# A change to a kernel

A Trainium2 kernel in raw Bass. Each change is traced through the code before it is run; then its result is given, and at the end why.

## The inputs

From the reference program:

~~~python
D_MODEL = 1024
BATCH = 1
SEQ = 512
DEPTH = 2
DEC_BATCH = 8
DEC_SEQ = 8
PAST_LEN = 4096
PAGE_SIZE = 128
CONV_WIDTH = 512
CONV_K = 3
RET_HEADS = 4
RET_DK = 128
RET_DV = 256
RET_QK_WIDTH = RET_HEADS * RET_DK
RET_V_WIDTH = RET_HEADS * RET_DV
RET_CHUNK = 128
MEM_LEN = 256
MEM_HEADS = 4
MEM_HEAD_DIM = 128
MEM_WIDTH = MEM_HEADS * MEM_HEAD_DIM
N_BRANCH = 3
D_FF = 4 * D_MODEL
ROPE_BASE = 10000.0
LN_EPS = 1e-5
GN_EPS = 1e-6
DEEPNORM_ALPHA = (2 * DEPTH) ** 0.25
DEEPNORM_BETA = (8 * DEPTH) ** -0.25
SPLITS = (CONV_WIDTH, CONV_WIDTH, CONV_WIDTH, RET_QK_WIDTH, RET_QK_WIDTH,
          RET_V_WIDTH, RET_V_WIDTH, MEM_WIDTH, N_BRANCH * D_MODEL)
IN_WIDTH = sum(SPLITS)
kernel_name = "hybrid_conv_retention_memory_deepnorm_step"
_drawn_inputs = setup_inputs
def setup_inputs(seed: int = 0) -> dict:
    key = jax.random.key(seed)
    ks = jax.random.split(key, 24)
    f32 = jnp.float32
    nrm = lambda k, shape, scale: jax.random.normal(k, shape, f32) * scale
    return {
        "x_prompt": nrm(ks[0], (BATCH, SEQ, D_MODEL), 1.0),
        "x_sample": nrm(ks[1], (DEC_BATCH, DEC_SEQ, D_MODEL), 1.0),
        "cache_mem_k": nrm(ks[2], (DEPTH, DEC_BATCH, MEM_LEN, MEM_HEADS, MEM_HEAD_DIM), 1.0),
        "cache_mem_v": nrm(ks[3], (DEPTH, DEC_BATCH, MEM_LEN, MEM_HEADS, MEM_HEAD_DIM), 1.0),
        "state_conv": nrm(ks[4], (DEPTH, DEC_BATCH, CONV_K - 1, CONV_WIDTH), 1.0),
        "state_ret": nrm(ks[5], (DEPTH, DEC_BATCH, RET_HEADS, RET_DK, RET_DV), RET_DK ** -0.5),
        "mem_prompt": nrm(ks[6], (BATCH, MEM_LEN, D_MODEL), 1.0),
        "w_in": nrm(ks[7], (DEPTH, D_MODEL, IN_WIDTH), D_MODEL ** -0.5),
        "b_gate": nrm(ks[8], (DEPTH, N_BRANCH * D_MODEL), 0.02),
        "conv_w": nrm(ks[9], (DEPTH, CONV_K, CONV_WIDTH), CONV_K ** -0.5),
        "ret_gn_g": 1.0 + nrm(ks[10], (DEPTH, RET_V_WIDTH), 0.02),
        "w_conv_out": nrm(ks[11], (DEPTH, CONV_WIDTH, D_MODEL), CONV_WIDTH ** -0.5),
        "w_ret_out": nrm(ks[12], (DEPTH, RET_V_WIDTH, D_MODEL), RET_V_WIDTH ** -0.5),
        "w_mem_out": nrm(ks[13], (DEPTH, MEM_WIDTH, D_MODEL), MEM_WIDTH ** -0.5),
        "w_out": nrm(ks[14], (DEPTH, D_MODEL, D_MODEL), DEEPNORM_BETA * D_MODEL ** -0.5),
        "w_mem_kv": nrm(ks[15], (DEPTH, D_MODEL, 2 * MEM_WIDTH), D_MODEL ** -0.5),
        "ln1_g": 1.0 + nrm(ks[16], (DEPTH, D_MODEL), 0.02),
        "ln1_b": nrm(ks[17], (DEPTH, D_MODEL), 0.02),
        "w_up": nrm(ks[18], (DEPTH, D_MODEL, D_FF), D_MODEL ** -0.5),
        "w_down": nrm(ks[19], (DEPTH, D_FF, D_MODEL), DEEPNORM_BETA * D_FF ** -0.5),
        "ln2_g": 1.0 + nrm(ks[20], (DEPTH, D_MODEL), 0.02),
        "ln2_b": nrm(ks[21], (DEPTH, D_MODEL), 0.02),
    }
def setup_inputs(seed=0):
    import zlib
    import numpy as np
    out = dict(_drawn_inputs(seed))
    spreads = {}
    factors = {'b_gate': 8.0, 'ret_gn_g': 8.0}
    for name, (base, spread) in spreads.items():
        noise = np.random.default_rng([zlib.crc32(name.encode()), seed]).standard_normal(out[name].shape)
        drawn = base * np.exp(spread * noise) if base else spread * noise
        out[name] = __import__('jax').numpy.asarray(drawn.astype(out[name].dtype))
    for name, factor in factors.items():
        out[name] = (out[name] * factor).astype(out[name].dtype)
    return out
~~~

## The kernel

This version passes the check below. Parts that the changes do not touch are left out, as marked.

~~~python
import numpy as np
import concourse.bass as bass
from concourse import mybir
F32 = mybir.dt.float32
F32R = mybir.dt.float32r
ALU = mybir.AluOpType
ACT = mybir.ActivationFunctionType
AX = mybir.AxisListType
DEPTH = 2
D = 1024
SEQ, NB, TS = 512, 8, 8
NS = NB * TS
N = NS + SEQ
HALF = N // 2
P = 128
KT = D // P
# ... lines 17 to 26 left out
PAD = NB * (TS + 2) + SEQ + 2
C_CB, C_CC, C_CH, C_RQ, C_MQ, C_GATE = 0, 512, 1024, 1536, 4608, 5120
T_RQK, T_RV, T_RG, T_RO, T_KV, T_MQ, T_CC, T_CH, T_CB = 0, 8, 16, 24, 40, 48, 52, 56, 60
T_AM, T_WO, T_FF, TILES = 64, 96, 104, 168
STATE_RING = 6
SEVEN = ((0, 0), (1, 0), (None, 1), (None, 2), (1, 1), (None, 3), (None, 4))
GRP = NB // 2
GT = GRP * TS
KV_RING = 5
SHIFT_TILES = 2
# ... lines 37 to 43 stand in the diff
K_QDP = K_DMS + H * NS
K_QDS = K_QDP + H * P
# ... lines 46 to 53 stand in the diff
for _c in range(NCH):
    SIDE[0] += [("sc", _c), ("kv", _c)]
# ... lines 56 to 74 left out
def layers(nc, xT, memT, kT_cache, v_cache, conv_state, ret_state, w_in, w_conv_out, w_ret_out,
# ... lines 76 to 78 left out
    def place(name, shape, dt, offset=None):
        size = 4 * int(np.prod(shape[1:]))
        if offset is None:
            offset, at[0] = at[0], at[0] + (size + 31) // 32 * 32
        return nc.alloc_sbuf_tensor_at(name, shape, dt, offset=offset)
    def here():
        return at[0]
    stage = place("stage", [P, 2, KT, 2 * P], F32)
    w_hi = place("w_hi", [P, RING, PIECE], F32R)
    w_lo = place("w_lo", [P, RING, PIECE], F32R)
    x_hi = place("x_hi", [P, KT, N], F32R)
    x_lo = place("x_lo", [P, KT, N], F32R)
    a_bhi = here()
    b_hi = place("b_hi", [P, KT, N], F32R)
    a_blo = here()
    b_lo = place("b_lo", [P, KT, N], F32R)
# ... lines 95 to 105 left out
    S = place("S", [P, H, DV], F32, a_r + 8192)
    on = place("on", [P, H, DV], F32, a_r + 12288)
    prod = place("prod", [P, 512], F32, a_r + 16384)
    a_g = here()
# ... lines 110 to 115 left out
    def c_at(name, shape, dt, first):
        return place(name, shape, dt, a_c + 4 * first)
# ... lines 118 to 149 left out
    s_raw = place("s_raw", [P, 4, HALF], F32, a_g)
    part = place("part", [P, 4, HALF], F32, a_g + 4 * 4 * HALF)
    relu_odd = place("relu_odd", [P, 2, N], F32, a_g + 4 * 8 * HALF)
    shift = c_at("shift", [P, N], F32, 9728)
    racc, dacc, sqacc, var = (place(n, [P, N], F32, a_g + 4 * N * i)
# ... lines 155 to 163 stand in the diff
    nb = place("nb", [P, 2, H], F32)
    rs = place("rs", [P, 2, H], F32)
# ... lines 166 to 176 left out
    def const3(first, a, b, p=P):
# ... lines 178 to 187 left out
    gp = nc.alloc_psum_tensor("gp", [P, 4, 512], F32)
    qb = nc.alloc_psum_tensor("qb", [P, 4, 512], F32)
    def pair(par):
        return gp[:, 2 * par:2 * par + 2, 0:HALF]
    COLS = (slice(0, HALF), slice(HALF, N))
    def halves(ap):
        return ap.rearrange("p (a b) -> p a b", a=2)
    sem = nc.alloc_semaphore
    split_done = sem("split_done")
    tile_done = sem("tile_done")
    pair_free = [sem(f"pair_free{i}") for i in range(2)]
    stage_full = [sem(f"stage_full{i}") for i in range(2)]
    hi_done = sem("hi_done")
# ... lines 201 to 204 left out
    table_in, vec_in, hist_in, mem_in = (sem(n) for n in ("table_in", "vec_in", "hist_in", "mem_in"))
    x_in = [[sem(f"x_in{h}_{p}") for p in range(KT // 2)] for h in range(2)]
    x_cast = [sem(f"x_cast{h}") for h in range(2)]
    rope_in = sem("rope_in")
# ... lines 209 to 254 left out
    s_made, s_high, s_split = sem("s_made"), sem("s_high"), sem("s_split")
    b12_in, t_made, t_high, t_split = sem("b12_in"), sem("t_made"), sem("t_high"), sem("t_split")
# ... lines 257 to 262 stand in the diff
        eng.wait_ge(side_full[bank], use(l, bank, tag))
    def drained(eng, l, bank, tag):
# ... lines 265 to 272 stand in the diff
        return sq[:, k % 2, COLS[h]]
    def seven_slot(w, n):
        return w[:, n // 2, n % 2 * 4 * P:(n % 2 + 1) * 4 * P].rearrange("p (k c) -> p k c", k=4)
    def value_rows(w, s, k):
        return w[:, s, k * 4 * P:(k + 1) * 4 * P]
    def value_bank(j, t):
# ... lines 279 to 294 stand in the diff
        return (relu, relu_odd)[p % 2]
# ... lines 296 to 298 left out
    def _(sp):
        def load(l, t, half, src, after=None):
            sp.wait_ge(split_done, l * TILES + (t + 2 if after is None else after))
            rows = src.shape[0] * src.shape[1] // P
            sp.dma_start(stage[:, half, 0:rows, :], src.rearrange("l (k p) c -> p (l k) c", p=P)).then_inc(stage_full[half], 16)
        def four(l, t, w, col, rows=slice(0, D), after=None):
            for i in range(2):
                load(l, t + 2 * i, i, w[bass.ds(l, 1), rows, bass.ds(col + i * 2 * P, 2 * P)], after)
        def value_loads(l, t, col):
            for s in range(RING):
                sp.wait_ge(split_done, l * TILES + t + (4 if t == T_RV else s + 1))
                for half in range(2):
                    src = w_in[bass.ds(l, 1), bass.ds(2 * s * P, 2 * P), bass.ds(col + half * 2 * P, 2 * P)]
# ... lines 312 to 353 left out
        for h in range(2):
            for k in range(KT):
                sp.wait_ge(y_ready[h], k + 1)
                sp.dma_start(yT[k * P:(k + 1) * P, COLS[h]], y[:, k, COLS[h]]).then_inc(y_out, 16)
        sp.wait_ge(y_out, 32 * KT)
        sp.wait_ge(km_out, 32 * DEPTH)
        sp.wait_ge(st_out, 16 * DEPTH)
        sp.wait_ge(tail_out, 16 * DEPTH)
        for i in range(STATE_RING):
            sp.wait_ge(s_out_done[i], 16 * state_loads(i) * DEPTH)
# ... lines 364 to 372 stand in the diff
                    pool.wait_ge(prod_done, 7 * behind[1] + min(2 * s + 2, 7))
                    if s == 1:
                        for i in (1, 0):
                            hidden_low(l, behind[0], 2, i)
                if s % 2 == 0 and not high_made:
                    pool.wait_ge(stage_full[s // 2], l * (TILES * 4) + first * 4 + 16)
                pool.sem_inc(split_begun, 1)
                nk = rows[s // 2]
                raw = stage[:, s // 2, 0:nk, (s % 2) * P:(s % 2 + 1) * P]
                hi, lo = (w[:, s, 0:nk * P].rearrange("p (k c) -> p k c", k=nk) for w in (w_hi, w_lo))
                if not high_made:
                    nc.gpsimd.tensor_scalar(hi, raw, 1.0, 1.0, ALU.mult, ALU.mult).then_inc(hi_done, 1)
                pool.wait_ge(hi_done, n + s + 1)
                for k in range(0, nk, 2):
                    ins = nc.gpsimd.tensor_tensor(lo[:, k:k + 2, :], raw[:, k:k + 2, :],
                                                  hi[:, k:k + 2, :].bitcast(F32), ALU.subtract)
                ins.then_inc(split_done, 1)
        def split_rows(l, first):
            n = l * TILES + first
            for s in range(RING):
                pool.wait_ge(tile_done, n + s + 1)
                pool.wait_ge(value_in[s], l * 64 + (first - T_RV) * 8 + 32)
                for k in range(2):
                    hi, lo = (value_rows(w, s, k).rearrange("p (a c) -> p a c", a=2) for w in (w_hi, w_lo))
                    raw = stage[:, :, 2 * s + k, :]
                    ins = nc.gpsimd.tensor_scalar(hi, raw, 1.0, 1.0, ALU.mult, ALU.mult)
                ins.then_inc(hi_done, 1)
                pool.wait_ge(hi_done, n + s + 1)
                for k in range(2):
                    hi, lo = (value_rows(w, s, k).rearrange("p (a c) -> p a c", a=2) for w in (w_hi, w_lo))
                    raw = stage[:, :, 2 * s + k, :]
                    for half in range(2):
                        ins = nc.gpsimd.tensor_tensor(lo[:, half, :], raw[:, half, :], hi[:, half, :].bitcast(F32),
                                                      ALU.subtract)
# ... lines 407 to 416 stand in the diff
                ins = nc.gpsimd.tensor_tensor(lo[:, k:k + 2, :], raw[:, k:k + 2, :], hi[:, k:k + 2, :].bitcast(F32),
# ... lines 418 to 426 stand in the diff
                split_rows(l, T_RV + j * RING)
            with pool.Fori(0, (T_KV - T_RG) // RING) as it:
# ... lines 429 to 440 left out
            for g in range(1, 4):
                for p in range(4):
# ... lines 443 to 445 left out
                    raw_low(l, g, p, 1)
# ... lines 447 to 458 stand in the diff
            pool.wait_ge(first_hi, q + 1)
            for k in (q % 4 * 2, q % 4 * 2 + 1):
                hi, lo = (w[:, q // 4 * 2:q // 4 * 2 + 2, k * P:(k + 1) * P] for w in (w_hi, w_lo))
# ... lines 462 to 464 left out
            if q % 4 == 3:
                pool.wait_ge(first_split, q + 1)
                pool.sem_inc(stage_full[q // 4], 16)
                pool.sem_inc(hi_done, 2)
# ... lines 469 to 472 left out
        for k in range(LAST_BY_POOL, KT):
            nc.gpsimd.tensor_tensor(r[:, k, COLS[1]], r[:, k, COLS[1]], racc[:, COLS[1]],
                                    ALU.subtract).then_inc(last_centred, 1)
    @block.tensor
    def _(pe):
        mm = nc.tensor.matmul
        pe.sem_inc(tile_done, RING)
        def turns(ks, by_half):
# ... lines 481 to 487 stand in the diff
            for at, (k, n, half) in enumerate(order):
# ... lines 489 to 495 stand in the diff
            last.then_inc(tile_done, 1)
        def half_product(l, t, part):
            i = t % 2
            if part == 0:
                pe.wait_ge(split_done, l * TILES + t + 1 + RING)
# ... lines 501 to 566 left out
        def tiles_of(buf, first=None):
# ... lines 568 to 579 left out
        def average(bank, rows, start=True, stop=True):
# ... lines 581 to 583 left out
        def norm_shift(l, x):
            pe.wait_ge(shift_sum, l * 2 + x + 1)
            for h in range(2):
                take(l, h, ("shift", x))
                average(h, racc[:, COLS[h]])
# ... lines 589 to 616 left out
        for l in range(DEPTH):
# ... lines 618 to 720 left out
            def sample_states(step, hp):
# ... lines 722 to 726 left out
                for h in (2 * hp, 2 * hp + 1):
                    for g in range(2):
                        rows = slice(g * GT, (g + 1) * GT)
# ... lines 730 to 733 left out
            def sample_turned():
                drained(pe, l, 2, ("o", "s"))
                take(l, 2, ("ot", "s"))
# ... lines 737 to 743 stand in the diff
            pe.wait_ge(v_ready, l * 5 + 5)
# ... lines 745 to 941 left out
            for i in range(4):
                product(l, T_WO + i, (T_WO + i) // 2, i, *M,
# ... lines 944 to 956 stand in the diff
                        for m, (w, x) in enumerate(((w_hi, hi), (w_hi, lo), (w_lo, hi))):
                            last = mm(gp[:, bank, 0:HALF], seven_slot(w, n)[:, k, :], x[k], start=(start and k == m == 0),
                                      stop=(k == 3 and m == 2), **({} if start else {"skip_group_check": True}))
                    last.then_inc(prod_done, 1)
                pe.wait_ge(raw_split, 3 * q + 1)
                pe.wait_ge(pair_free[0], l * (TILES // 2) + half_t + 1)
                one(0, a, rows_of(0, 0), True)
# ... lines 964 to 984 stand in the diff
                if first:
                    four_a(l, T_FF, ks_between=lambda: norm_stats(l, 0, 1))
                    four_b(l, T_FF, relu_a)
                    for i in range(4, 8):
                        product(l, T_FF + i, (T_FF + i) // 2, i, *X)
# ... lines 990 to 1000 stand in the diff
            for g in range(1, 4):
# ... lines 1002 to 1005 left out
    def _(act):
        act_fn = nc.scalar.activation
        for p in range(KT // 2):
            rows = slice(2 * p * P, (2 * p + 2) * P)
# ... lines 1010 to 1032 left out
        for l in range(DEPTH):
# ... lines 1034 to 1367 left out
            for j in range(4):
                tile_is_done(act, l, T_FF + j)
                act.wait_ge(hidden_a, l * 4 + j + 1)
                act_fn(relu4[:, j, :], gp[:, j, 0:HALF], ACT.Relu).then_inc(relu_in, 1)
                act.wait_ge(relu_in, l * 8 + j + 1)
                act.sem_inc(pair_free[j // 2], 1)
# ... lines 1374 to 1377 left out
            def sums_high(k):
                act.wait_ge(s_made, l * 4 + k + 1)
# ... lines 1380 to 1445 stand in the diff
        vec_ = nc.vector
        steps = [0]
# ... lines 1448 to 1460 left out
        for h in range(2):
            for k in range(KT):
                dve.wait_ge(x_cast[h], k + 1)
                vec_.tensor_tensor(x_lo[:, k, COLS[h]], r[:, k, COLS[h]], x_hi[:, k, COLS[h]].bitcast(F32),
                                   ALU.subtract).then_inc(x_ready[h], 1)
        dve.wait_ge(rope_in, 16)
        for h in range(2):
            dve.wait_ge(x_ready[h], 8)
        for l in range(DEPTH):
            dve.sem_clear(dve_step)
            steps[0] = 0
            def rotate(dst, pair_of, cols):
                link(vec_.tensor_tensor(pair_of[:, 0], pair_of[:, 0], table_sb[:, K_COS + cols.start:K_COS + cols.stop],
                                        ALU.mult))
# ... lines 1475 to 1480 stand in the diff
            for j in range(4):
                dve.wait_ge(rot_in, l * 8 + j + 1)
                rotate(qT[:, j], rot4[:, j], COLS[1]).then_inc(rot_done, 1)
            for i in range(4, 8):
                dve.wait_ge(rot_in, l * 8 + i + 1)
                rotate(kT[:, i - 4], rot[:, i % 2], slice(0, N)).then_inc(rot_done, 1)
# ... lines 1487 to 1561 left out
            def new_state(step, hp):
                for g in range(2):
                    filled(dve, l, g, ("kvs", 2 * step + hp))
                    for h in (2 * hp, 2 * hp + 1):
                        s = s_in(2 * step + g)[:, h, :]
                        ins = vec_.scalar_tensor_tensor(s, s, G_TS[h], qb[:, g, (h % 2) * DV:(h % 2 + 1) * DV],
                                                        ALU.mult, ALU.add)
# ... lines 1569 to 1575 stand in the diff
            group_norm(0, H)
# ... lines 1577 to 1803 left out
                def low(h, k):
                    if not last:
                        dve.wait_ge(xh_in[h], n * 8 + k + 1)
                        vec_.scalar_tensor_tensor(x_lo[:, k, COLS[h]], r[:, k, COLS[h]], vcol(b + k),
                                                  x_hi[:, k, COLS[h]].bitcast(F32), ALU.add,
                                                  ALU.subtract).then_inc(x_ready[h], 1)
# ... lines 1810 to 1899 left out
            def hidden(i, t, cols):
                link(vec_.tensor_tensor(t, t, t, ALU.mult))
                link(vec_.tensor_copy(b_hi[:, i, cols], t))
# ... lines 1903 to 1909 stand in the diff
                    ins = vec_.tensor_tensor(x_sum[:, i, :], x_hi[:, 4 * i + k, :].bitcast(F32),
                                             x_lo[:, 4 * i + k, :].bitcast(F32), ALU.add)
# ... lines 1912 to 1916 left out
                vec_.tensor_tensor(s_raw[:, 3, :], a12, s_raw[:, 1, :], ALU.subtract).then_inc(s_made, 1)
            def row_sums_low(k):
                dve.wait_ge(s_high, l * 4 + k + 1)
# ... lines 1920 to 1959 stand in the diff
            def up_projection(g):
                for p in range(4):
                    more = p < 3
# ... lines 1963 to 1976 left out
                    quarter_out(g, p, 3)
# ... lines 1978 to 1986 stand in the diff
                dve.wait_ge(relu_a, l * 4 + j + 1)
                hidden(j, relu4[:, j, :], COLS[0]).then_inc(hidden_a, 1)
            for j in range(4):
                dve.wait_ge(relu_in, l * 8 + j + 1)
                hidden(j, relu4[:, j, :], COLS[1]).then_inc(hid_ready, 1)
            for i in range(4, 8):
                dve.wait_ge(relu_in, l * 8 + i + 1)
                hidden(i, relu[:, i % 2, :], slice(0, N)).then_inc(hid_ready, 1)
            dve.wait_ge(r_ready, l * 8 + 8)
# ... lines 1996 to 2017 stand in the diff
                    dve.wait_ge(x_ready[h], l * 16 + 24)
# ... lines 2019 to 2053 left out
    ins = {
        "xT": c(np.concatenate([a["x_sample"].reshape(NS, D), a["x_prompt"].reshape(SEQ, D)]).T),
        "memT": c(a["mem_prompt"].reshape(ML, D).T),
        "kT_cache": c(a["cache_mem_k"].transpose(0, 1, 4, 3, 2).reshape(DEPTH, NB, P, H * ML)),
        "v_cache": c(a["cache_mem_v"].reshape(DEPTH, NB, ML, CW)),
        "conv_state": c(a["state_conv"].reshape(DEPTH, NB, 2, 4, P).transpose(0, 4, 3, 1, 2).reshape(DEPTH, P, 64)),
# ... lines 2060 to 2062 left out
        ins[w] = c(a[w])
# ... lines 2064 to 2082 left out
~~~

## The check

Each version is built for the chip and then run in the instruction-level simulator with its race detector on. The run must end, and the outputs must be finite and agree with the reference within bounds. A version can fail by a data race, a semaphore race, a deadlock, NaN or inf, wrong values, a read of memory that it has not written, or a refusal by the build. The simulator fills memory that was never written with NaN and refuses most reads of bytes that still belong to an earlier tile.

## Change 1, to the kernel above

~~~diff
--- before.py
+++ after.py
@@ -37,7 +37,8 @@
 LAST_BY_POOL = 3
 RING = 4
 PIECE = KT * P
-K_COS = 0
+K_MEAN = 0
+K_COS = K_MEAN + P
 K_SIN = K_COS + N
 K_DMP = K_SIN + N
 K_DMS = K_DMP + H * P
@@ -46,8 +47,7 @@
 K_KDP = K_QDS + H * NS
 K_KDS = K_KDP + H
 K_ID = K_KDS + H * GRP
-K_MEAN = K_ID + P
-K_ALL = K_MEAN + P
+K_ALL = K_ID + P
 V_BG, V_GN, V_CONV, V_LG1, V_LB1, V_LG2, V_LB2 = 0, 24, 32, 44, 52, 60, 68
 V_ALL = 76
 SIDE = [[("v", 0)], [("v", 1)], [("v", 1)], [("v", 1)]]
@@ -155,9 +155,16 @@
                               for i, n in enumerate(("racc", "dacc", "sqacc", "var")))
     sq_more = place("sq_more", [P, HALF], F32, a_g + 16 * N)
     sq = place("sq", [P, 2, N], F32, a_g + 20 * N)
+    a_table = here() + 4 * K_COS
     table_sb = place("table_sb", [P, K_ALL], F32)
+    tmp = place("tmp", [P, 2, N], F32)
+    place("h_rest", [P, 1192], F32)
+    h_four = place("h_four", [P, 4, 4, HALF], F32R, a_table)
+    h_more = place("h_more", [P, 2, HALF], F32R, a_table + 4 * 16 * HALF)
+    assert a_table + 4 * 18 * HALF <= here()
+    h_sum = c_at("h_sum", [P, 4, HALF], F32R, 2 * N + 32 * HALF)
+    h_end = place("h_end", [P, 2, HALF], F32R, a_g + 4 * 12 * HALF)
     vec = place("vec", [P, V_ALL], F32)
-    tmp = place("tmp", [P, 2, N], F32)
     hist = place("hist", [P, H, NB, 2], F32)
     tail = place("tail", [P, H, 2 * (NB + 1)], F32)
     mx = place("mx", [P, 2, H], F32)
@@ -257,6 +264,8 @@
     raw_high, raw_split = sem("raw_high"), sem("raw_split")
     prod_done, part_in, quarter_made = sem("prod_done"), sem("part_in"), sem("quarter_made")
     act_made, act_high = sem("act_made"), sem("act_high")
+    h_pool, h_dve, h_high, h_split = sem("h_pool"), sem("h_dve"), sem("h_high"), sem("h_split")
+    down_part, down_added = sem("down_part"), sem("down_added")
     hid_ready = sem("hid_ready")
     km_out, st_out, tail_out, y_out = sem("km_out"), sem("st_out"), sem("tail_out"), sem("y_out")
     def filled(eng, l, bank, tag):
@@ -265,8 +274,32 @@
         eng.wait_ge(side_free[bank], use(l, bank, tag) + 1)
     def tile_is_done(eng, l, t):
         eng.wait_ge(tile_done, l * TILES + t + 1 + RING)
-    def pair_no(l, g, p):
+    def up_no(l, g, p):
         return (l * 3 + g - 1) * 4 + p
+    def down_no(l, g, p):
+        return (l * 2 + g - 1) * 3 + p - 1
+    def hidden_no(l, g, p):
+        return (l * 2 + g - 1) * 4 + p
+    def pair_no(l, g, p, down=False):
+        return l * 18 + 7 * (g - 1) + (p + 3 if down else p)
+    def first_tile(g, p, down=False):
+        return T_FF + 16 * g + (8 if down else 0) + 2 * p
+    def other_bank(g, p, down=False):
+        return (0, 3)[(p + (1 if down else 0) + (1 if g == 2 else 0)) % 2]
+    def plain_banks(g, m):
+        if g == 2:
+            return slice(1, 4, 2) if m % 2 == 0 else slice(0, 3, 2)
+        return slice(2 * (m % 2), 2 * (m % 2) + 2)
+    def high_sums(k):
+        return x_hi[:, 0:4, COLS[1]] if k == 3 else h_four[:, k, :, :]
+    def low_sums(k):
+        if k == 3:
+            return ((0, h_more[:, :, :]), (2, h_end[:, :, :]))
+        return ((0, (h_four[:, 3, :, :], h_sum[:, :, :], x_lo[:, 0:4, COLS[1]])[k]),)
+    def low_sum(k, i):
+        if k == 3:
+            return (h_more if i < 2 else h_end)[:, i % 2, :]
+        return low_sums(k)[0][1][:, i, :]
     def square_of(h, k):
         if h == 1 and k >= 6:
             return var[:, COLS[1]] if k == 6 else sq_more[:, :]
@@ -279,16 +312,17 @@
         if j == 0:
             return gp[:, t - 1, :] if t else qb[:, 0, :]
         return (gp[:, 3, :], qb[:, 2, :], qb[:, 3, :], qb[:, 1, :], gp[:, 2, :])[t]
-    def quarter(p, k_half, column):
-        return stage[:, p % 2, 4 * k_half:4 * k_half + 4, column * P:(column + 1) * P]
-    def pair_landed(eng, l, g, p):
-        t = T_FF + 16 * g + 2 * p
+    def quarter(p, k_half, column, down=False):
+        rows = slice(k_half, KT, 2) if down else slice(4 * k_half, 4 * k_half + 4)
+        return stage[:, p % 2, rows, column * P:(column + 1) * P]
+    def pair_landed(eng, l, g, p, down=False):
+        t = first_tile(g, p, down)
         eng.wait_ge(stage_full[p % 2], l * (TILES * 4) + (t - t % 4) * 4 + 16)
-    def seven_free(eng, l, g, p, n):
-        if p == 0:
-            tile_is_done(eng, l, T_FF + 16 * g - 4 + n // 2)
+    def seven_free(eng, l, g, p, n, down=False):
+        if (down and p == 1 and n < 4) or (not down and p == 0 and g == 1):
+            tile_is_done(eng, l, first_tile(g, p, down) - (2 if down else 4) + n // 2)
         else:
-            eng.wait_ge(prod_done, 7 * pair_no(l, g, p - 1) + n + 1)
+            eng.wait_ge(prod_done, 7 * (pair_no(l, g, p, down) - 1) + n + 1)
     def t_sum(i):
         return qb[:, i, :].rearrange("p (k c) -> p k c", k=4)
     def relu_of(p):
@@ -364,9 +398,9 @@
     @block.gpsimd
     def _(pool):
         pool.sem_inc(split_done, RING)
-        def split_four(l, first, rows=(KT, KT), high_made=False, behind=None):
+        def split_four(l, first, rows=(KT, KT), high_made=False, behind=None, slots=RING):
             n = l * TILES + first
-            for s in range(RING):
+            for s in range(slots):
                 if behind is None:
                     pool.wait_ge(tile_done, n + s + 1)
                 else:
@@ -407,10 +441,10 @@
                 ins.then_inc(split_done, 1)
             for half in range(2):
                 pool.sem_inc(stage_full[half], 16)
-        def raw_low(l, g, p, i):
+        def raw_low(l, g, p, i, down=False):
             n = (0, 1, 4)[i]
-            q = pair_no(l, g, p)
-            raw = quarter(p, *SEVEN[n])
+            q = pair_no(l, g, p, down)
+            raw = quarter(p, *SEVEN[n], down)
             hi, lo = seven_slot(w_hi, n), seven_slot(w_lo, n)
             pool.wait_ge(raw_high, 3 * q + i + 1)
             for k in (0, 2):
@@ -418,9 +452,28 @@
                                               ALU.subtract)
             ins.then_inc(raw_split, 1)
         def hidden_low(l, g, p, i):
-            pool.wait_ge(act_high, 2 * pair_no(l, g, p) + 2 - i)
+            pool.wait_ge(act_high, 2 * up_no(l, g, p) + 2 - i)
             nc.gpsimd.tensor_tensor(b_lo[:, 2 * p + i, :], relu_of(p)[:, i, :], b_hi[:, 2 * p + i, :].bitcast(F32),
                                     ALU.subtract).then_inc(hid_ready, 1)
+        def hidden_sums(l, g, p):
+            t, no = relu_of(p), hidden_no(l, g, p)
+            (a11, a12), (a21, a22) = ([t[:, i, COLS[h]] for i in range(2)] for h in range(2))
+            pool.wait_ge(act_made, 2 * up_no(l, g, p) + 2)
+            if g == 1 and p == 0:
+                pool.wait_ge(s_split, l * 4 + 4)
+            if no:
+                pool.wait_ge(h_split, no)
+            minus = nc.gpsimd.tensor_tensor
+            minus(s_raw[:, 0, :], a21, a22, ALU.add).then_inc(h_pool, 1)
+            pool.wait_ge(h_pool, 3 * no + 1)
+            minus(s_raw[:, 1, :], s_raw[:, 0, :], a11, ALU.subtract).then_inc(h_pool, 1)
+            pool.wait_ge(h_pool, 3 * no + 2)
+            minus(s_raw[:, 3, :], a12, s_raw[:, 1, :], ALU.subtract).then_inc(h_pool, 1)
+        def pair_split(l, g, p, down):
+            pool.wait_ge(raw_split, 3 * pair_no(l, g, p, down) + 3)
+            pool.wait_ge(t_made, 4 * pair_no(l, g, p, down) + 4)
+            pool.sem_inc(hi_done, 2)
+            pool.sem_inc(split_done, 2)
         def layer(l, last):
             split_four(l, RING)
             for j in range(2):
@@ -447,12 +500,20 @@
                     if p >= 2:
                         hidden_low(l, g, p - 2, 0)
                     raw_low(l, g, p, 2)
-                    pool.wait_ge(raw_split, 3 * pair_no(l, g, p) + 3)
-                    pool.wait_ge(t_made, 4 * pair_no(l, g, p) + 4)
-                    pool.sem_inc(hi_done, 2)
-                    pool.sem_inc(split_done, 2)
-                split_four(l, T_FF + 16 * g + 8, behind=(g, pair_no(l, g, 3)))
-                split_four(l, T_FF + 16 * g + 12)
+                    pair_split(l, g, p, False)
+                    if p >= 2 and g < 3:
+                        hidden_sums(l, g, p - 2)
+                if g == 3:
+                    split_four(l, T_FF + 16 * g + 8, behind=(g, pair_no(l, g, 3)))
+                    split_four(l, T_FF + 16 * g + 12)
+                    continue
+                split_four(l, T_FF + 16 * g + 8, behind=(g, pair_no(l, g, 3)), slots=2)
+                hidden_sums(l, g, 2)
+                hidden_sums(l, g, 3)
+                for p in range(1, 4):
+                    for i in range(3):
+                        raw_low(l, g, p, i, True)
+                    pair_split(l, g, p, True)
             if not last:
                 split_four(l, TILES, high_made=True)
         for q in range(KT):
@@ -481,7 +542,7 @@
             if by_half:
                 return [(k, n, half) for half in range(2) for k in ks for n in range(3)]
             return [(k, n, half) for k in ks for n in range(3) for half in range(2)]
-        def product(l, t, half_t, i, hi, lo, nk=KT, wait_k=None, within=None, by_half=False):
+        def product(l, t, half_t, i, hi, lo, nk=KT, wait_k=None, within=None, by_half=False, banks=None):
             pe.wait_ge(split_done, l * TILES + t + 1 + RING)
             pe.wait_ge(pair_free[i % 2], l * (TILES // 2) + half_t + 1)
             order, last = turns(range(nk), by_half), None
@@ -489,7 +550,8 @@
                 if wait_k is not None and n == half == 0:
                     wait_k(k)
                 w, x = ((w_hi, hi), (w_hi, lo), (w_lo, hi))[n]
-                last = mm(gp[:, 2 * (i % 2) + half, 0:HALF], w[:, i % 4, k * P:(k + 1) * P], x(k, half),
+                bank = 2 * (i % 2) + half if banks is None else banks[half]
+                last = mm(gp[:, bank, 0:HALF], w[:, i % 4, k * P:(k + 1) * P], x(k, half),
                           start=(k == n == 0), stop=(k == nk - 1 and n == 2))
                 if within is not None and at == len(order) // 2 - 1:
                     within()
@@ -737,7 +799,7 @@
                 for n in range(4):
                     last = transpose(qb[:, 2, n * P:(n + 1) * P], on[:, n // 2, (n % 2) * P:(n % 2 + 1) * P])
                 last.then_inc(side_full[2], 1)
-            pe.wait_ge(table_in, 16)
+            pe.wait_ge(table_in, 16 * (l + 1))
             pe.wait_ge(rot_done, l * 8 + 8 + 2)
             scores(0)
             swish(0, 0)
@@ -944,13 +1006,22 @@
                         wait_k=(lambda k: pe.wait_ge(m_ready, l * 8 + k + 1)) if i == 0 else None,
                         within=(lambda: norm_shift(l, 0)) if i == SHIFT_TILES else None)
             closing_four(l, T_WO + 4, 0, *M)
-            def seven_products(g, p):
-                q, half_t = pair_no(l, g, p), (T_FF + 16 * g + 2 * p) // 2
-                a, b, c = (0, 3)[p % 2], 2, 1
+            def seven_products(g, p, down=False):
+                q, half_t = pair_no(l, g, p, down), first_tile(g, p, down) // 2
+                a, b, c = other_bank(g, p, down), 2, 1
                 def rows_of(k_half, half):
+                    if down:
+                        return [[x[:, 2 * k + k_half, COLS[half]] for k in range(4)] for x in (b_hi, b_lo)]
                     return [[x[:, 4 * k_half + k, COLS[half]] for k in range(4)] for x in (x_hi, x_lo)]
                 def rows_sum(i):
+                    if down:
+                        return [[high_sums(k)[:, i, :] for k in range(4)], [low_sum(k, i) for k in range(4)]]
                     return [[x[:, i, k, :] for k in range(4)] for x in (s_hi, s_lo)]
+                def kept(up_parts, sem_down, count):
+                    if down:
+                        pe.wait_ge(sem_down, count)
+                    else:
+                        pe.wait_ge(part_in, 4 * up_no(l, g, p) + up_parts)
                 def one(n, bank, rows, start):
                     hi, lo = rows
                     for k in range(4):
@@ -964,21 +1035,27 @@
                 pe.wait_ge(raw_split, 3 * q + 2)
                 pe.wait_ge(pair_free[1], l * (TILES // 2) + half_t + 1)
                 one(1, b, rows_of(1, 0), True)
-                if g == 1 and p == 0:
+                if g == 1 and p == 0 and not down:
                     pe.wait_ge(s_split, l * 4 + 4)
+                if down and p == 1:
+                    pe.wait_ge(h_split, hidden_no(l, g, 3) + 1)
                 pe.wait_ge(t_split, 4 * q + 1)
                 one(2, c, rows_sum(0), True)
                 pe.wait_ge(t_split, 4 * q + 2)
-                pe.wait_ge(part_in, 4 * q + 1)
+                d = down_no(l, g, p)
+                kept(1, down_added, 8 * d + 1)
                 one(3, a, rows_sum(1), False)
                 pe.wait_ge(raw_split, 3 * q + 3)
-                pe.wait_ge(part_in, 4 * q + 2)
+                kept(2, down_part, 2 * d + 1)
                 one(4, c, rows_sum(3), False)
                 pe.wait_ge(t_split, 4 * q + 3)
-                pe.wait_ge(part_in, 4 * q + 3)
+                kept(3, down_part, 2 * d + 2)
                 one(5, a, rows_sum(2), False)
                 pe.wait_ge(t_split, 4 * q + 4)
-                pe.wait_ge(quarter_made, 4 * q + 1)
+                if down:
+                    pe.wait_ge(down_added, 8 * d + 2)
+                else:
+                    pe.wait_ge(quarter_made, 4 * up_no(l, g, p) + 1)
                 one(6, b, rows_of(1, 1), True)
                 pe.sem_inc(tile_done, 2)
             def mlp(g, first=False, last=False):
@@ -990,11 +1067,16 @@
                 else:
                     for p in range(4):
                         seven_products(g, p)
-                for i in range(4 if last else 8):
+                seven = g in (1, 2)
+                for i in range(4 if last else 2 if seven else 8):
                     product(l, g * 16 + T_FF + 8 + i, g * 8 + (T_FF + 8 + i) // 2, i, *B,
                             wait_k=(lambda k: pe.wait_ge(hid_ready, l * 32 + g * 8 + (k + 1 if first else k // 2 * 2 + 2)
-                                                         + 2)) if i == 0 else None, by_half=(g > 0 and i == 1),
-                            within=(lambda: norm_shift(l, 1)) if last and i == SHIFT_TILES else None)
+                                                         + 2)) if i == 0 else None, by_half=(last and i == 1),
+                            within=(lambda: norm_shift(l, 1)) if last and i == SHIFT_TILES else None,
+                            banks=((1, 3), (0, 2))[i] if g == 2 else None)
+                if seven:
+                    for p in range(1, 4):
+                        seven_products(g, p, True)
                 if last:
                     closing_four(l, TILES - 4, 1, *B)
             mlp(0, first=True)
@@ -1380,66 +1462,105 @@
                 if k:
                     act.wait_ge(s_split, l * 4 + k)
                 act_fn(s_hi[:, :, k, :], s_raw[:, :, :], ACT.Copy).then_inc(s_high, 1)
-            def raw_to_bank(g, p):
-                q = pair_no(l, g, p)
-                pair_landed(act, l, g, p)
+            def raw_to_bank(g, p, down=False):
+                q = pair_no(l, g, p, down)
+                pair_landed(act, l, g, p, down)
                 if q:
                     act.wait_ge(t_split, 4 * q - 1)
-                act_fn(t_sum(2), quarter(p, 0, 1), ACT.Copy).then_inc(b12_in, 1)
-            def seven_high(g, p, n):
-                q = pair_no(l, g, p)
-                seven_free(act, l, g, p, n)
+                act_fn(t_sum(2), quarter(p, 0, 1, down), ACT.Copy).then_inc(b12_in, 1)
+            def seven_high(g, p, n, down=False):
+                q = pair_no(l, g, p, down)
+                seven_free(act, l, g, p, n, down)
                 k_half, i = SEVEN[n]
                 if k_half is not None:
-                    act_fn(seven_slot(w_hi, n), quarter(p, k_half, i), ACT.Copy).then_inc(raw_high, 1)
+                    act_fn(seven_slot(w_hi, n), quarter(p, k_half, i, down), ACT.Copy).then_inc(raw_high, 1)
                 else:
                     act.wait_ge(t_made, 4 * q + i)
                     act_fn(seven_slot(w_hi, n), t_sum((0, 1, 2, 3)[i - 1]), ACT.Copy).then_inc(t_high, 1)
-            def keep_part(q, n, bank, i):
-                act.wait_ge(prod_done, 7 * q + n + 1)
+            def keep_part(g, p, n, bank, i):
+                q = up_no(l, g, p)
+                act.wait_ge(prod_done, 7 * pair_no(l, g, p) + n + 1)
                 if q:
                     act.wait_ge(quarter_made, 4 * (q - 1) + 4)
+                if g > 1 and p == 0:
+                    act.wait_ge(down_added, 8 * down_no(l, g - 1, 3) + 8)
                 act_fn(part[:, i, :], gp[:, bank, 0:HALF], ACT.Copy).then_inc(part_in, 1)
+            def keep_down(g, p, n, bank, i):
+                d = down_no(l, g, p)
+                act.wait_ge(prod_done, 7 * pair_no(l, g, p, True) + n + 1)
+                act.wait_ge(quarter_made, 4 * up_no(l, g, 3) + 4)
+                if p > 1:
+                    act.wait_ge(down_added, 8 * (d - 1) + 8)
+                act_fn(part[:, i, :], gp[:, bank, 0:HALF], ACT.Copy).then_inc(down_part, 1)
+            def hidden_sums_high(g, p):
+                no = hidden_no(l, g, p)
+                act.wait_ge(h_pool, 3 * no + 3)
+                act.wait_ge(h_dve, no + 1)
+                act_fn(high_sums(p), s_raw[:, :, :], ACT.Copy).then_inc(h_high, 1)
             def hidden_high(g, p, i):
-                q = pair_no(l, g, p)
+                q = up_no(l, g, p)
                 act.wait_ge(act_made, 2 * q + 2 - i)
                 act_fn(b_hi[:, 2 * p + i, :], relu_of(p)[:, i, :], ACT.Copy).then_inc(act_high, 1)
             for g in range(1, 4):
                 if g == 1:
                     sums_high(0)
                     sums_high(1)
-                raw_to_bank(g, 0)
-                if g == 1:
+                    raw_to_bank(g, 0)
                     sums_high(2)
-                for n in range(7):
-                    if g == 1 and n == 6:
-                        sums_high(3)
-                    seven_high(g, 0, n)
+                    for n in range(7):
+                        if n == 6:
+                            sums_high(3)
+                        seven_high(g, 0, n)
+                if g == 3 and l < DEPTH - 1:
+                    act.wait_ge(prod_done, 7 * pair_no(l, 2, 3, True) + 7)
+                    act.dma_start(table_sb[:, K_COS:K_DMP], table[:, K_COS:K_DMP]).then_inc(rope_in, 16)
+                    act.dma_start(table_sb[:, K_DMP:K_ALL], table[:, K_DMP:K_ALL]).then_inc(table_in, 16)
                 for p in range(4):
-                    q, a, more = pair_no(l, g, p), (0, 3)[p % 2], p < 3
+                    a, more = other_bank(g, p), p < 3
                     if more:
                         raw_to_bank(g, p + 1)
-                    keep_part(q, 0, a, 0)
+                    keep_part(g, p, 0, a, 0)
                     if more:
                         seven_high(g, p + 1, 0)
                     if p:
                         hidden_high(g, p - 1, 0)
                     if more:
                         seven_high(g, p + 1, 1)
-                    keep_part(q, 2, 1, 1)
+                    keep_part(g, p, 2, 1, 1)
                     if more:
                         seven_high(g, p + 1, 2)
-                    keep_part(q, 3, a, 2)
+                    keep_part(g, p, 3, a, 2)
+                    if p >= 2 and g < 3:
+                        hidden_sums_high(g, p - 2)
                     if more:
                         seven_high(g, p + 1, 3)
                         seven_high(g, p + 1, 4)
-                    keep_part(q, 5, a, 3)
+                    keep_part(g, p, 5, a, 3)
                     if more:
                         seven_high(g, p + 1, 5)
                     hidden_high(g, p, 1)
                     if more:
                         seven_high(g, p + 1, 6)
                 hidden_high(g, 3, 0)
+                if g == 3:
+                    continue
+                raw_to_bank(g, 1, True)
+                hidden_sums_high(g, 2)
+                hidden_sums_high(g, 3)
+                for n in range(7):
+                    seven_high(g, 1, n, True)
+                for p in range(1, 4):
+                    a, after = other_bank(g, p, True), (g, p + 1, True) if p < 3 else (g + 1, 0, False)
+                    def next_high(n):
+                        seven_high(*after[:2], n, after[2])
+                    raw_to_bank(*after)
+                    next_high(0)
+                    next_high(1)
+                    keep_down(g, p, 2, 1, 1)
+                    next_high(2)
+                    keep_down(g, p, 3, a, 2)
+                    for n in range(3, 7):
+                        next_high(n)
             norm(1, (lambda j: rot_first_half(l + 1, j)) if l < DEPTH - 1 else (lambda j: None))
     @block.vector
     def _(dve):
@@ -1475,6 +1596,8 @@
                 link(vec_.tensor_tensor(pair_of[:, 1], pair_of[:, 1], table_sb[:, K_SIN + cols.start:K_SIN + cols.stop],
                                         ALU.mult))
                 return vec_.tensor_tensor(dst[:, cols], pair_of[:, 0], pair_of[:, 1], ALU.add)
+            if l:
+                dve.wait_ge(rope_in, 16 * (l + 1))
             for j in range(4):
                 dve.wait_ge(rot_a, l * 4 + j + 1)
                 rotate(qT[:, j], rot4[:, j], COLS[0]).then_inc(rot_a_done, 1)
@@ -1569,7 +1692,7 @@
                     ins.then_inc(side_free[g], 1)
             link(vec_.memset(S[:, :, :], 0.0))
             dve.wait_ge(rot_done, l * 8 + 8 + 2)
-            dve.wait_ge(table_in, 16)
+            dve.wait_ge(table_in, 16 * (l + 1))
             decays(0)
             spread(0, H)
             state(0)
@@ -1903,7 +2026,7 @@
                 return vec_.tensor_tensor(b_lo[:, i, cols], t, b_hi[:, i, cols].bitcast(F32), ALU.subtract)
             def down(g, m):
                 tile_is_done(dve, l, g * 16 + T_FF + 8 + m)
-                vec_.tensor_tensor(halves(r[:, m, :]), halves(r[:, m, :]), pair(m % 2),
+                vec_.tensor_tensor(halves(r[:, m, :]), halves(r[:, m, :]), gp[:, plain_banks(g, m), 0:HALF],
                                    ALU.add).then_inc(pair_free[m % 2], 1)
             def row_sums(k):
                 for i in range(2):
@@ -1920,40 +2043,92 @@
                 vec_.tensor_tensor(s_lo[:, :, k, :], s_raw[:, :, :], s_hi[:, :, k, :].bitcast(F32),
                                    ALU.subtract).then_inc(s_split, 1)
                 dve.wait_ge(s_split, l * 4 + k + 1)
-            def weight_sum(g, p, i):
-                q = pair_no(l, g, p)
+            def weight_sum(g, p, i, down=False):
+                q = pair_no(l, g, p, down)
                 minus = vec_.tensor_tensor
                 if i == 1:
-                    pair_landed(dve, l, g, p)
+                    pair_landed(dve, l, g, p, down)
                     dve.wait_ge(b12_in, q + 1)
-                    ins = minus(t_sum(0), t_sum(2), quarter(p, 0, 0), ALU.subtract)
+                    ins = minus(t_sum(0), t_sum(2), quarter(p, 0, 0, down), ALU.subtract)
                 elif i == 2:
-                    ins = minus(t_sum(1), quarter(p, 1, 1), t_sum(0), ALU.subtract)
+                    ins = minus(t_sum(1), quarter(p, 1, 1, down), t_sum(0), ALU.subtract)
                 elif i == 3:
-                    ins = minus(t_sum(2), quarter(p, 1, 1), t_sum(2), ALU.subtract)
+                    ins = minus(t_sum(2), quarter(p, 1, 1, down), t_sum(2), ALU.subtract)
                 else:
-                    ins = minus(t_sum(3), quarter(p, 1, 0), t_sum(1), ALU.subtract)
+                    ins = minus(t_sum(3), quarter(p, 1, 0, down), t_sum(1), ALU.subtract)
                 ins.then_inc(t_made, 1)
                 dve.wait_ge(t_made, 4 * q + i)
-            def sum_low(g, p, i):
-                q, n = pair_no(l, g, p), (2, 3, 5, 6)[i - 1]
+            def sum_low(g, p, i, down=False):
+                q, n = pair_no(l, g, p, down), (2, 3, 5, 6)[i - 1]
                 dve.wait_ge(t_high, 4 * q + i)
                 vec_.tensor_tensor(seven_slot(w_lo, n), t_sum(i - 1), seven_slot(w_hi, n).bitcast(F32),
                                    ALU.subtract).then_inc(t_split, 1)
+            def hidden_sum(g, p):
+                t, no = relu_of(p), hidden_no(l, g, p)
+                dve.wait_ge(act_made, 2 * up_no(l, g, p) + 2)
+                if no:
+                    dve.wait_ge(h_split, no)
+                vec_.tensor_tensor(s_raw[:, 2, :], t[:, 0, COLS[0]], t[:, 0, COLS[1]], ALU.subtract).then_inc(h_dve, 1)
+            def hidden_sums_low(g, p):
+                no = hidden_no(l, g, p)
+                dve.wait_ge(h_high, no + 1)
+                for first, lo in low_sums(p):
+                    many = slice(first, first + lo.shape[1])
+                    ins = vec_.tensor_tensor(lo, s_raw[:, many, :], high_sums(p)[:, many, :].bitcast(F32), ALU.subtract)
+                ins.then_inc(h_split, 1)
             def quarter_out(g, p, which):
-                q = pair_no(l, g, p)
-                t, a = relu_of(p), (0, 3)[p % 2]
+                q, u = pair_no(l, g, p), up_no(l, g, p)
+                t, a = relu_of(p), other_bank(g, p)
                 n, parts, i, bank, column, half = ((2, 1, 0, 2, 0, 0), (5, 3, 2, 1, 1, 0),
                                                    (6, 4, 1, a, 1, 1), (7, 4, 3, 2, 0, 1))[which]
                 if which == 0:
                     dve.wait_ge(hid_ready, l * 32 + g * 8 + max(2 * p - 2, 0) + 2)
+                    if (g, p) > (1, 1) and (g, p) < (3, 2):
+                        no = hidden_no(l, g, p - 2) if p >= 2 else hidden_no(l, g - 1, p + 2)
+                        dve.wait_ge(h_pool, 3 * no + 3)
+                        dve.wait_ge(h_dve, no + 1)
                 dve.wait_ge(prod_done, 7 * q + n)
-                dve.wait_ge(part_in, 4 * q + parts)
+                dve.wait_ge(part_in, 4 * u + parts)
                 vec_.tensor_tensor(t[:, column, COLS[half]], part[:, i, :], gp[:, bank, 0:HALF],
                                    ALU.add).then_inc(quarter_made, 1)
-                dve.wait_ge(quarter_made, 4 * q + which + 1)
+                dve.wait_ge(quarter_made, 4 * u + which + 1)
                 if which % 2:
                     dve.sem_inc(pair_free[which // 2], 1)
+            def quarter_added(g, p, which):
+                q, d, a = pair_no(l, g, p, True), down_no(l, g, p), other_bank(g, p, True)
+                n, parts, column, half, bank = ((1, 0, 0, 0, a), (2, 0, 0, 0, 2), (3, 1, 1, 1, None), (4, 2, 1, 0, None),
+                                                (5, 2, 1, 0, 1), (6, 2, 1, 1, a), (6, 2, 0, 1, a), (7, 2, 0, 1, 2))[which]
+                rows = r[:, 2 * p + column, COLS[half]]
+                dve.wait_ge(prod_done, 7 * q + n)
+                if parts:
+                    dve.wait_ge(down_part, 2 * d + parts)
+                src = part[:, parts, :] if bank is None else gp[:, bank, 0:HALF]
+                vec_.tensor_tensor(rows, rows, src, ALU.add).then_inc(down_added, 1)
+                dve.wait_ge(down_added, 8 * d + which + 1)
+                if which in (4, 7):
+                    dve.sem_inc(pair_free[which // 5], 1)
+            def down_pair(g, p):
+                after = (g, p + 1, True) if p < 3 else (g + 1, 0, False)
+                def made(i):
+                    weight_sum(*after[:2], i, after[2])
+                def low(i):
+                    sum_low(*after[:2], i, after[2])
+                made(1)
+                quarter_added(g, p, 0)
+                quarter_added(g, p, 1)
+                low(1)
+                made(2)
+                made(3)
+                quarter_added(g, p, 2)
+                low(2)
+                made(4)
+                quarter_added(g, p, 3)
+                quarter_added(g, p, 4)
+                quarter_added(g, p, 5)
+                quarter_added(g, p, 6)
+                low(3)
+                quarter_added(g, p, 7)
+                low(4)
             def squared(p, i):
                 t = relu_of(p)[:, i, :]
                 vec_.scalar_tensor_tensor(t, t, 0.0, t, ALU.max, ALU.mult).then_inc(act_made, 1)
@@ -1978,9 +2153,14 @@
                     squared(p, 0)
                     if more:
                         sum_low(g, p + 1, 4)
+                    if g < 3:
+                        if p >= 2:
+                            hidden_sums_low(g, p - 2)
+                        if p in (0, 2):
+                            hidden_sum(g, p // 2)
                 dve.wait_ge(hid_ready, l * 32 + g * 8 + 6 + 2)
                 for i in (1, 0):
-                    dve.wait_ge(act_high, 2 * pair_no(l, g, 3) + 2 - i)
+                    dve.wait_ge(act_high, 2 * up_no(l, g, 3) + 2 - i)
                     vec_.tensor_tensor(b_lo[:, 6 + i, :], relu_odd[:, i, :], b_hi[:, 6 + i, :].bitcast(F32),
                                        ALU.subtract).then_inc(hid_ready, 1)
             for j in range(4):
@@ -1996,22 +2176,36 @@
             for g in range(4):
                 if g:
                     up_projection(g)
-                if g < 3:
+                if g == 0:
                     for m in range(KT):
                         down(g, m)
-                        if g == 0:
-                            (row_sums_low if m % 2 else row_sums)(m // 2)
+                        (row_sums_low if m % 2 else row_sums)(m // 2)
                         if m == 4:
-                            weight_sum(g + 1, 0, 1)
+                            weight_sum(1, 0, 1)
                         elif m == 5:
-                            sum_low(g + 1, 0, 1)
-                            weight_sum(g + 1, 0, 2)
-                            weight_sum(g + 1, 0, 3)
-                            sum_low(g + 1, 0, 2)
-                            weight_sum(g + 1, 0, 4)
+                            sum_low(1, 0, 1)
+                            weight_sum(1, 0, 2)
+                            weight_sum(1, 0, 3)
+                            sum_low(1, 0, 2)
+                            weight_sum(1, 0, 4)
                         elif m == 6:
-                            sum_low(g + 1, 0, 3)
-                    sum_low(g + 1, 0, 4)
+                            sum_low(1, 0, 3)
+                    sum_low(1, 0, 4)
+                elif g < 3:
+                    hidden_sum(g, 2)
+                    hidden_sums_low(g, 2)
+                    hidden_sum(g, 3)
+                    hidden_sums_low(g, 3)
+                    weight_sum(g, 1, 1, True)
+                    down(g, 0)
+                    weight_sum(g, 1, 2, True)
+                    weight_sum(g, 1, 3, True)
+                    weight_sum(g, 1, 4, True)
+                    down(g, 1)
+                    for i in range(1, 5):
+                        sum_low(g, 1, i, True)
+                    for p in range(1, 4):
+                        down_pair(g, p)
             norm(1, lambda m: None)
             if l < DEPTH - 1:
                 for h in range(2):
~~~

### Trace

1. Hunks, in order.
- Constants: `K_MEAN` moves to 0, `K_COS` = 128.
- Placement: `tmp` and `h_rest` follow `table_sb`; new `h_four`, `h_more`, `h_sum`, `h_end`.
- Six new semaphores; new numbering, bank and sum-home helpers; `quarter`, `pair_landed`, `seven_free` take `down`.
- Pool: `slots`, `hidden_sums`, `pair_split`, down pairs for g = 1, 2.
- PE: `banks`; `table_in` wait 16(l+1); seven-product down pairs after two plain tiles.
- ACT: `keep_down`, `hidden_sums_high`, table reload at g = 3, down loop.
- DVE: `rope_in` and `table_in` waits, `plain_banks`, `hidden_sum`, `hidden_sums_low`, `quarter_added`, `down_pair`.

2. Does the assert hold? With H = 4: K_ALL = 128+1152+512+256+512+256+4+16+128 = 2964 floats = 11856 B, padded to 11872. From `K_COS`: 11360 + 4608 (`tmp`) + 4768 (`h_rest`) = 20736 B = 4·18·288. Equal, so it holds. The SBUF total cannot be formed; growth is 4768 B.

3. Do the other homes overlap live data? `relu_odd` ends at 12·HALF floats, where `h_end` starts; `h_end` ends at 14·HALF = 7N, the end of `sq`, which serves the norms. `h_sum` spans floats 10368 to 11520, above `shift` (9728 to 10304); the size of that region is left out. `x_hi`/`x_lo[:, 0:4, COLS[1]]` are reused: the up products read `rows_of(0, 0)`, `(1, 0)`, `(1, 1)` only, so rows 0 to 3 of the second half are dead after `row_sums`.

4. Numbering. `pair_no`, layer 0: up 0–3, down 4–6, up 7–10, down 11–13, up 14–17; layer 1 starts at 18. Each engine walks pairs in this order, so 7q, 3q, 4q are contiguous. `part_in`, `quarter_made`, `act_made` use `up_no`. Per group Pool gives `split_done` 8 + 2 + 6 = 16, and PE gives `tile_done` the same. Down p = 1 is tile 130, stage half 1, wait 128·4+16 = 528, the load of that half.

5. Arithmetic. s0 = a21+a22, s1 = s0−a11, s2 = a11−a21, s3 = a12−s1; t0 = b12−b11, t1 = b22−t0, t2 = b22−b12, t3 = b21−t1. Contraction halves are even and odd rows on both sides (`slice(k_half, KT, 2)`, `2 * k + k_half`, column i of `relu_of(p)`). `quarter_added` gives C11 = P0+P1, C12 = (P0+P3)+(P2+P4), C22 = P2+U, C21 = U+P6, with U = P0+P3+P5. Expanding C21: P0+P3+P5 = a21·b11 + a22·(b11−b12+b22), and P6 = a22·(b21−b22+b12−b11), sum a21·b11 + a22·b21. Correct.

6. Banks. Bank a runs 0,3,0,3 | 0,3,0 | 3,0,3,0 | 3,0,3 | 0,3,0,3. For g = 1 the plain tiles use (0,1), (2,3); down p = 1 starts in bank 0 after `pair_free[0]` from `down(1, 0)`. For g = 2 up p = 3 still holds 0 and 2, so tile 0 takes (1,3) after `pair_free[0]` (bank 1 read), tile 1 takes (0,2) after `pair_free[1]`; `plain_banks` matches, and down p = 1 takes 3, freed by `down(2, 0)`. In `quarter_added`, 4//5 = 0 and 7//5 = 1: one increment each per pair. The next pair's a was last read one pair earlier.

7. Two engines on one bank inside a down pair? The Trainium skill, "PSUM — Partial Sum Buffer", makes that an error even for two reads. P3 waits `down_added` 8d+1 (DVE read of a), P4 `down_part` 2d+1, P5 2d+2, P6 `down_added` 8d+2. DVE reads bank 1 after P4 and a after P5, both behind the ACT copies. The `start=False` products add in banks that no other start clears in between.

8. Weight slots. Plain tiles use slots 0, 1; `seven_free` holds n < 4 on tiles 128 and 129 and n ≥ 4 on pair 3's products. Could the trailing `pe.sem_inc(tile_done, 2)` of pair 4 meet the wait for tile 129? It stands behind `t_split` 4q+4, which follows `seven_high` n = 6, issued after ACT's wait for tile 129. No ambiguity remains.

9. `s_raw`, `relu`, `part`. Pool and DVE rewrite `s_raw` after `h_split` ≥ no; ACT copies after `h_pool` 3no+3 and `h_dve` no+1; first use waits `s_split`. `quarter_out` (1,2) waits sums no 0, (2,0) no 2, (3,1) no 7. `keep_part` at p = 0, g > 1 waits `down_added` 24 (g = 2), then 48. PE reads the sums after `h_split` 4, when all four k and `h_more`, `h_end` are written under their names.

10. Cycles. `quarter_out(1,2,0)` needs Pool's `hidden_sums(0)`, placed after `pair_split(2)`, whose `t_made` comes from DVE trip p = 1, and `h_dve` 1 from the end of trip 0. `quarter_out(1,3,0)` needs `hidden_sums(1)`: `h_split` 1 and `h_dve` 2 both come at the end of trip 2, behind ACT's copy in its p = 2, which needs no product of pair 2 past P3. After trip 3 the chain sum(2), high(2), low(2), sum(3), high(3), low(3) advances; `raw_to_bank` ahead of it needs `pair_split(3)`, the load and `t_split` 4q−1, which DVE gives in trip 2. In `down_pair`, `low(1)` needs P2 only, and P3 needs `quarter_added` 0, issued before it; `low(3)` needs P5, `low(4)` P6. Every wait points backwards.

11. Table reload. ACT waits `prod_done` 7·13+7 = 98, past the last PE read of `h_four`; DVE's reads precede it through `h_split`. Both DMAs go HWDGE on separate semaphores, one in flight each; layer 1 waits for 32 on DVE (`rope_in`, `table_in`) and PE (`table_in`). `K_MEAN` lies below `a_table` and survives.

12. Who writes `table_sb[:, 0:128]`? The first load is left out and unchanged; whether it starts at 0 or at `K_COS` cannot be read here.

13. Removed block: six slots of `split_four` per group go, and with them twelve `pool.sem_inc(split_begun, 1)` per layer, which `pair_split` does not replace. Any waits on `split_begun` would stand in the left-out lines, so this stays undecided. The removed `stage_full` and `tile_done` waits are replaced by `raw_high` chains behind `pair_landed` and `seven_free`.

14. Operands. Pool's new adds touch SBUF only and wait on `h_pool` between dependent steps. DVE takes at most one PSUM input; all SBUF inputs start at partition 0. Each `r` update waits on `down_added` before the next.

15. Weighing. The printed lines show no fault: counts, banks, algebra and orderings close. Two points rest on unseen lines: the first load of the mean block (an unwritten read if it starts at `K_COS`) and any `split_begun` waits (a hang in layer 1 if they count per layer). The riskiest new access is the reload over `h_four`, closed by `act.wait_ge(prod_done, 7 * pair_no(l, 2, 3, True) + 7)`. The forecast is a pass, with moderate confidence.

Verdict before the run: it passes the check (chance of passing: 60 in 100).

### Result

The version failed with a data race.

~~~text
PsumBankConflict: PSUM bank conflict (core 0): DVE READ(qb) and the earlier Activation READ(qb) both use PSUM bank 4, partitions 0-31, and nothing orders them: the earlier instruction is Activation instruction #343 and engine DVE is only synchronized with Activation instructions through #340.
Prior Instruction I-19833 : ACT Activation wait:S[t_made]>=17 out=[dt.float32r@w_hi_50_set+1024:[[4096, 128], [1, 512]]] in=[dt.float32@qb_set:[[2048, 128], [1, 512]], 0, 1, 0] func=ActivationFunctionType.Copy  update:S[t_high]++1
Current Instruction I-23045 : DVE TensorTensor out=[dt.float32@qb_set+512:[[2048, 128], [1, 512]]] in=[dt.float32@stage_49_set+2432:[[4096, 128], [512, 4], [1, 128]], dt.float32@qb_set:[[2048, 128], [1, 512]]] op=AluOpType.subtract  update:S[t_made]++1
Prior Instruction Traceback:
  File 
~~~

## Trying a fix

The message names two reads of `qb` bank 0 (PSUM bank 4). The prior one waits `t_made` 17 = 4·4+1 and writes `w_hi`+1024: ACT's `seven_high` n = 2 of pair 4, reading `t_sum(0)`. The current one writes `qb`+512 from `stage`+2432: `weight_sum(1, 1, 2, True)`, also reading `t_sum(0)`. After `t_made` 17 both may run. In `down_pair`, `low(1)` waits `t_high` before `made(2)`; the new plain-tile block issues sums 2, 3, 4 before any `sum_low`. The same slip sits on bank 1: n = 3 reads `t_sum(1)` beside `weight_sum` 4. The repair puts `sum_low` 1 before sum 2 and `sum_low` 2 before sum 4, the order used elsewhere, without new semaphores. The printed traceback is cut.

~~~diff
--- before.py
+++ after.py
@@ -2199,9 +2199,11 @@
                     weight_sum(g, 1, 1, True)
                     down(g, 0)
+                    sum_low(g, 1, 1, True)
                     weight_sum(g, 1, 2, True)
                     weight_sum(g, 1, 3, True)
+                    sum_low(g, 1, 2, True)
                     weight_sum(g, 1, 4, True)
                     down(g, 1)
-                    for i in range(1, 5):
+                    for i in range(3, 5):
                         sum_low(g, 1, i, True)
                     for p in range(1, 4):
~~~

`sum_low` 1 waits `t_high` 4q+1 and `sum_low` 2 waits 4q+2, so DVE's rereads follow ACT's. The new risk is a cycle: both now precede `down(g, 1)` and need ACT behind tile 129 in group 1. That tile needs `pair_free[1]` from `quarter_out`, not `down(g, 1)`, so none forms. Counts and space are unchanged. Any left-out `split_begun` waits and the first table load remain the main doubts, with any later hazard that this early stop hid. Chance of passing: 72 in 100.

The patched version passed the check.

The run confirms that the change holds with `sum_low` 1 and 2 moved forward. The same reads and waits stay, but the waits in `sum_low` 1 and 2 now stand before sums 2 and 4, so the patch cures the fault (not run on a chip). It gives up an overlap: sums 2 to 4 now stand behind ACT's n = 2, hence behind tile 129 for g = 1. The `t_sum(1)` half was not tested alone. The doubts over left-out lines, `split_begun` and the first table load, caused no failure here.

## Why change 1 failed

The rule comes from the Trainium skill, "PSUM — Partial Sum Buffer": two engines may not access one bank × quadrant at once, even for two reads.

In the passing kernel `sum_low(g + 1, 0, 1)` stood before sum 2 and `sum_low(g + 1, 0, 2)` before sum 4. The wait inside each, `dve.wait_ge(t_high, 4 * q + i)`, protected the bank. On a chip, an overlap in time raises `PSUM_COLLISION` and can corrupt the reads.

The trace in hindsight. Step 7 asked "Two engines on one bank inside a down pair?" and cited the right rule, but tested only the `gp` banks. No step tested the `t_sum` banks in `qb`, which ACT (`seven_high`) and DVE (`weight_sum`) both read, for two engines at once. Step 1 did not list the new order in the `elif g < 3:` branch, and step 10 looked at `low(1)` only for cycles. The printed diff shows that the first down pair of a group lost the old interleaving.

Step 15's "The printed lines show no fault" is therefore false, and so is its claim that banks and orderings close. Its two open points, the mean block load and `split_begun`, did not make the patched version fail: it passed with both left as they were.

To carry over. When calls on one engine are reordered or batched, list the waits inside each deferred call and check which cross-engine pair on a PSUM bank each one ordered. Two reads of one bank by ScalarE and VectorE need ordering too, where they touch a common quadrant.
